# A change to a kernel

A Trainium2 kernel in Tile for eight cores. Each change is traced through the code before it is run; then its result is given, and at the end why.

## The reference

~~~python
import jax, jax.numpy as jnp
from jax import lax
import numpy as np
D_MODEL = 1024
BATCH = 1
SEQ = 512
DEPTH = 1
MIX_WIDTH = D_MODEL
CONV_WIDTH = MIX_WIDTH // 2
CONV_GROUPS = 8
CONV_K = 3
MLSTM_HEADS = 4
MLSTM_V_DIM = (MIX_WIDTH - CONV_WIDTH) // MLSTM_HEADS
MLSTM_QK_DIM = MLSTM_V_DIM // 2
CHUNK = 128
D_FF = 2816
FFN_RESIDUAL_SCALE = 0.5
EPS = 1e-6
NEG_INF = -1e30
IN_SIZES = (CONV_WIDTH, CONV_WIDTH, CONV_WIDTH,
            MLSTM_HEADS * MLSTM_QK_DIM, MLSTM_HEADS * MLSTM_QK_DIM,
            MLSTM_HEADS * MLSTM_V_DIM, MLSTM_HEADS * MLSTM_V_DIM,
            2 * MLSTM_HEADS, 2 * MLSTM_HEADS)
W_IN_COLS = sum(IN_SIZES)
kernel_name = "hybrid_conv_mlstm_macaron_sandwich_encoder"
def rmsnorm(x, g):
    x32 = x.astype(jnp.float32)
    y = x32 * lax.rsqrt(jnp.mean(x32 * x32, axis=-1, keepdims=True) + EPS)
    return (y * g.astype(jnp.float32)).astype(x.dtype)
def swiglu(x, w_in, w_out):
    gate, up = jnp.split(x @ w_in, 2, axis=-1)
    return (jax.nn.silu(gate) * up) @ w_out
def mlstm_chunkwise(q, k, v, li, lf):
    B, H, S, DK = q.shape
    DV = v.shape[-1]
    NC = S // CHUNK
    q = q.reshape(B, H, NC, CHUNK, DK)
    k = k.reshape(B, H, NC, CHUNK, DK)
    v = v.reshape(B, H, NC, CHUNK, DV)
    li = li.reshape(B, H, NC, CHUNK)
    lf = lf.reshape(B, H, NC, CHUNK)
    b = jnp.cumsum(lf, axis=-1)
    g = b[..., -1]
    causal = jnp.tril(jnp.ones((CHUNK, CHUNK), dtype=bool))
    D = jnp.where(causal, b[..., :, None] - b[..., None, :] + li[..., None, :], NEG_INF)
    m_intra = jnp.max(D, axis=-1)
    w = g[..., None] - b + li
    m_chunk = jnp.max(w, axis=-1)
    e = jnp.exp(w - m_chunk[..., None])
    C_chunk = jnp.einsum('bhcl,bhclk,bhclv->bhckv', e, k, v)
    n_chunk = jnp.einsum('bhcl,bhclk->bhck', e, k)
    def step(carry, inp):
        C, n, m = carry
        g_c, Cc, nc, mc = inp
        m_new = jnp.maximum(g_c + m, mc)
        a = jnp.exp(g_c + m - m_new)
        s = jnp.exp(mc - m_new)
        C_new = a[..., None, None] * C + s[..., None, None] * Cc
        n_new = a[..., None] * n + s[..., None] * nc
        return (C_new, n_new, m_new), (C, n, m)
    init = (jnp.zeros((B, H, DK, DV), jnp.float32),
            jnp.zeros((B, H, DK), jnp.float32),
            jnp.full((B, H), NEG_INF, jnp.float32))
    xs = (jnp.moveaxis(g, 2, 0), jnp.moveaxis(C_chunk, 2, 0),
          jnp.moveaxis(n_chunk, 2, 0), jnp.moveaxis(m_chunk, 2, 0))
    _, (C_prev, n_prev, m_prev) = lax.scan(step, init, xs)
    C_prev = jnp.moveaxis(C_prev, 0, 2)
    n_prev = jnp.moveaxis(n_prev, 0, 2)
    m_prev = jnp.moveaxis(m_prev, 0, 2)
    m_inter = b + m_prev[..., None]
    m_t = jnp.maximum(m_inter, m_intra)
    P = jnp.exp(D - m_t[..., None]) * jnp.einsum('bhctk,bhcsk->bhcts', q, k)
    inter = jnp.exp(m_inter - m_t)
    numer = inter[..., None] * jnp.einsum('bhctk,bhckv->bhctv', q, C_prev) \
        + jnp.einsum('bhcts,bhcsv->bhctv', P, v)
    denom = inter * jnp.einsum('bhctk,bhck->bhct', q, n_prev) + jnp.sum(P, axis=-1)
    h = numer / jnp.maximum(jnp.abs(denom), jnp.exp(-m_t))[..., None]
    return h.reshape(B, H, S, DV)
def mixer(xn, w_in, conv_w, conv_b, gate_i_bias, gate_f_bias, head_gain, w_out):
    Bsz, S, _ = xn.shape
    H, DK, DV = MLSTM_HEADS, MLSTM_QK_DIM, MLSTM_V_DIM
    split_points = [int(p) for p in np.cumsum(IN_SIZES)[:-1]]
    bg, cg, hc, q, k, v, o, ig, fg = jnp.split(xn @ w_in, split_points, axis=-1)
    u = cg * hc
    u = lax.conv_general_dilated(u, conv_w[:, None, :].astype(u.dtype), window_strides=(1,),
                                 padding=[(1, 1)], dimension_numbers=('NWC', 'WIO', 'NWC'),
                                 feature_group_count=CONV_WIDTH)
    y_conv = bg * (u + conv_b.astype(u.dtype))
    def heads(t, d):
        return t.reshape(Bsz, S, H, d).transpose(0, 2, 1, 3).astype(jnp.float32)
    qh = heads(q, DK) * (DK ** -0.5)
    kh = heads(k, DK)
    vh = heads(v, DV)
    li = (ig.astype(jnp.float32) + gate_i_bias.astype(jnp.float32)).reshape(Bsz, S, 2, H).transpose(2, 0, 3, 1)
    lf = jax.nn.log_sigmoid(fg.astype(jnp.float32) + gate_f_bias.astype(jnp.float32)).reshape(Bsz, S, 2, H).transpose(2, 0, 3, 1)
    h_fwd = mlstm_chunkwise(qh, kh, vh, li[0], lf[0])
    flip = lambda t: jnp.flip(t, axis=2)
    h_bwd = flip(mlstm_chunkwise(flip(qh), flip(kh), flip(vh), flip(li[1]), flip(lf[1])))
    h = h_fwd + h_bwd
    h = h * lax.rsqrt(jnp.mean(h * h, axis=-1, keepdims=True) + EPS) \
        * head_gain.astype(jnp.float32).reshape(H, 1, DV)
    h = h.transpose(0, 2, 1, 3).reshape(Bsz, S, H * DV).astype(xn.dtype)
    y_mlstm = jax.nn.sigmoid(o) * h
    return jnp.concatenate([y_conv, y_mlstm], axis=-1) @ w_out
def setup_float32(seed: int = 0) -> dict:
    key = jax.random.key(0)
    ks = jax.random.split(key, 20)
    H = MLSTM_HEADS
    def nrm(k, shape, scale):
        return jax.random.normal(k, shape, jnp.float32) * scale
    def gain(k, n):
        return 1.0 + 0.05 * jax.random.normal(k, (DEPTH, n), jnp.float32)
    f_bias = jnp.tile(jnp.linspace(3.0, 6.0, H, dtype=jnp.float32), 2)[None, :] + nrm(ks[12], (DEPTH, 2 * H), 0.1)
    return {
        'x': jax.random.normal(ks[0], (BATCH, SEQ, D_MODEL), jnp.float32),
        'norm_ffn1_pre': gain(ks[1], D_MODEL),
        'norm_ffn1_post': gain(ks[2], D_MODEL),
        'w_ffn1_in': nrm(ks[3], (DEPTH, D_MODEL, 2 * D_FF), D_MODEL ** -0.5),
        'w_ffn1_out': nrm(ks[4], (DEPTH, D_FF, D_MODEL), D_FF ** -0.5),
        'norm_mix_pre': gain(ks[5], D_MODEL),
        'norm_mix_post': gain(ks[6], D_MODEL),
        'w_mix_in': nrm(ks[7], (DEPTH, D_MODEL, W_IN_COLS), D_MODEL ** -0.5),
        'conv_w': nrm(ks[8], (DEPTH, CONV_K, CONV_WIDTH), CONV_K ** -0.5),
        'conv_b': nrm(ks[9], (DEPTH, CONV_WIDTH), 0.02),
        'gate_i_bias': nrm(ks[10], (DEPTH, 2 * H), 0.1),
        'gate_f_bias': f_bias,
        'mlstm_norm': gain(ks[11], H * MLSTM_V_DIM),
        'w_mix_out': nrm(ks[13], (DEPTH, MIX_WIDTH, D_MODEL), MIX_WIDTH ** -0.5),
        'norm_ffn2_pre': gain(ks[14], D_MODEL),
        'norm_ffn2_post': gain(ks[15], D_MODEL),
        'w_ffn2_in': nrm(ks[16], (DEPTH, D_MODEL, 2 * D_FF), D_MODEL ** -0.5),
        'w_ffn2_out': nrm(ks[17], (DEPTH, D_FF, D_MODEL), D_FF ** -0.5),
    }
def reference_float32(x, norm_ffn1_pre, norm_ffn1_post, w_ffn1_in, w_ffn1_out,
              norm_mix_pre, norm_mix_post, w_mix_in, conv_w, conv_b,
              gate_i_bias, gate_f_bias, mlstm_norm, w_mix_out,
              norm_ffn2_pre, norm_ffn2_post, w_ffn2_in, w_ffn2_out):
    for l in range(DEPTH):
        h = swiglu(rmsnorm(x, norm_ffn1_pre[l]), w_ffn1_in[l], w_ffn1_out[l])
        x = x + FFN_RESIDUAL_SCALE * rmsnorm(h, norm_ffn1_post[l])
        h = mixer(rmsnorm(x, norm_mix_pre[l]), w_mix_in[l], conv_w[l], conv_b[l],
                  gate_i_bias[l], gate_f_bias[l], mlstm_norm[l], w_mix_out[l])
        x = x + rmsnorm(h, norm_mix_post[l])
        h = swiglu(rmsnorm(x, norm_ffn2_pre[l]), w_ffn2_in[l], w_ffn2_out[l])
        x = x + FFN_RESIDUAL_SCALE * rmsnorm(h, norm_ffn2_post[l])
    return x
_drawn_inputs = setup_float32
def setup_float32(seed=0):
    import zlib
    import numpy as np
    out = dict(_drawn_inputs(seed))
    spreads = {}
    factors = {'conv_b': 4.499, 'gate_i_bias': 8.0, 'mlstm_norm': 3.206, 'norm_ffn2_post': 3.637}
    for name, (base, spread) in spreads.items():
        noise = np.random.default_rng([zlib.crc32(name.encode()), seed]).standard_normal(out[name].shape)
        drawn = base * np.exp(spread * noise) if base else spread * noise
        out[name] = __import__('jax').numpy.asarray(drawn.astype(out[name].dtype))
    for name, factor in factors.items():
        out[name] = (out[name] * factor).astype(out[name].dtype)
    return out
def setup_inputs():
    return {k: jnp.asarray(v).astype(jnp.bfloat16) for k, v in setup_float32(0).items()}
def reference(**inputs):
    out = reference_float32(**{k: v.astype(jnp.float32) for k, v in inputs.items()})
    return jax.tree.map(lambda v: v.astype(jnp.bfloat16), out)
~~~

## The kernel

This version passes the check below. Parts that the changes do not touch are left out, as marked.

~~~python
from contextlib import contextmanager
import concourse.bass as bass
from concourse import mybir
from concourse.masks import make_identity
BF = mybir.dt.bfloat16
F32 = mybir.dt.float32
I32 = mybir.dt.int32
ALU = mybir.AluOpType
ACT = mybir.ActivationFunctionType
ET = mybir.EngineType
AX = mybir.AxisListType
G8 = [list(range(8))]
EPS = 1e-6
D = 1024
FF = 352
MS = [128, 128, 96]
LNSET = "natural_log_exp_and_others"
SILUSET = "silu_and_others"
DOUBLE = {
    "hT", "sg", "gs", "ur", "pnsq", "pnl", "pnr", "pn_z", "pn_xg", "pn_zg", "rsq", "ur_c", "bg_c", "prsq", "prl", "prr", "pr_g", "pr_xn0", "pr_xn1", "E", "den", "hx", "hh", "hs", "hj",
    "hl", "hr", "yt", "xb", "xf0", "xf1", "cgs", "eo_", "fn_xs", "fn_l", "fn_ss", "fn_r",
}
def input_shard_spec():
    r = ("core_a", "core_b", "hbm")
    return {"w_ffn1_out": (None, r, None), "w_ffn2_out": (None, r, None)}
PARTS = [[(0, 4), (4, 4)], [(0, 4), (4, 2), (6, 2)]]
class K:
    def __init__(self, tc, ins, outs):
        self.tc, self.nc, self.ins, self.out = tc, tc.nc, ins, outs[0]
    def pt(self, tag, shape, dtype=F32):
        return self.psum.tile(shape, dtype, name=f"ps_{tag}", tag=tag, bufs=6 if tag == "big" else 2)
    def wt(self, name, shape, dtype=F32):
        return self.work.tile(shape, dtype, name=name, tag=name, bufs=2 if name in DOUBLE else 1)
    def ct(self, name, shape, dtype=F32):
        return self.const.tile(shape, dtype, name=name)
    def warm(self, n, tag="big", cols=512, one=False):
        for i in range(n):
            if not (one and i):
                p = self.pt(tag, [128, cols])
            self.nc.tensor.matmul(p[:], lhsT=self.onesb[:], rhs=self.wz[:, 0:cols], start=True, stop=True)
    def load_ffn_in(self, name, tile, ks):
        w = self.ins[name]
        for k in ks:
            for gu in range(2):
                src = w[0, 256 * k : 256 * (k + 1), bass.ds(self.pid * FF + gu * 2816, FF)]
                self.nc.sync.dma_start(out=tile[:, 2 * k : 2 * k + 2, gu, :], in_=src.rearrange("(k p) f -> p k f", p=128))
    def load_ffn_out(self, name, tile):
        nc, w = self.nc, self.ins[name]
        nc.sync.dma_start(out=tile[:, 0:2, :], in_=w[0, 0:256, :].rearrange("(k p) f -> p k f", p=128))
        nc.sync.dma_start(out=tile[0:96, 2, :], in_=w[0, 256:352, :])
    def ldx(self, c, hfs):
        for hf in hfs:
            r = 384 - 128 * c if hf else 128 * c
            self.nc.sync.dma_start(out=self.xt[c][hf][:], in_=self.ins["x"][0, r : r + 128, :])
    def load_x(self):
        self.xt = [[self.ct(f"xt{c}{hf}", [128, D], BF) for hf in range(2)] for c in range(2)]
        self.vg = self.ct("vg", [8, 128], BF)
        self.nc.scalar.dma_start(out=self.vg[:], in_=self.ins["norm_ffn1_pre"][0, :].rearrange("(f p) -> f p", p=128))
        self.ldx(0, (0, 1))
# ... lines 60 to 63 left out
        self.w1i = self.ct("w1i", [128, 8, 2, FF], BF)
        self.w1o = self.ct("w1o", [128, 3, D], BF)
# ... lines 66 to 87 left out
        def cols(dst, col, n):
            nc.sync.dma_start(out=dst, in_=wm[0, :, bass.ds(col, n)].rearrange("(k p) f -> p k f", p=128))
        self.wall = self.ct("wall", [128, 8, 260], BF)
        self.wo = self.ct("wo", [128, 8, 128], BF)
# ... lines 92 to 100 left out
    def loads_late(self):
        nc, h = self.nc, self.h
        nc.vector.memset(self.wo[:, :, 0:1], 0.0)
        nc.vector.memset(self.wmo[:, :, 0:1], 0.0)
        wm = self.ins["w_mix_in"]
        for dst, col in ((self.wo[:], h * 128 + 2560),):
            nc.sync.dma_start(out=dst, in_=wm[0, :, bass.ds(col, 128)].rearrange("(k p) f -> p k f", p=128))
        for j in range(2):
            nc.sync.dma_start(out=self.wmo[:, j, :], in_=self.ins["w_mix_out"][0, bass.ds(h * 128 + 512 * j, 128), :])
    def loads2(self):
        nc = self.nc
        nc.vector.memset(self.w1i[:, :, :, 0:1], 0.0)
        nc.vector.memset(self.w1o[:, :, 0:1], 0.0)
        self.load_ffn_in("w_ffn2_in", self.w1i, range(4))
        self.load_ffn_out("w_ffn2_out", self.w1o)
# ... lines 116 to 135 left out
    def setup_small(self):
# ... lines 137 to 142 left out
        nc.vector.tensor_copy(self.vec[:], pv[:])
        nc.vector.tensor_scalar(self.vec[:, 0:8], self.vec[:, 0:8], 0.5, None, ALU.mult)
        nc.vector.tensor_scalar(self.vec[:, 32:40], self.vec[:, 32:40], 0.5, None, ALU.mult)
        self.vec2 = self.ct("vec2", [128, 8], F32)
        nc.vector.tensor_tensor(self.vec2[:], self.vec[:, 16:24], self.vec[:, 24:32], ALU.mult)
# ... lines 148 to 154 left out
    def setup_mixer(self):
        nc = self.nc
        g = nc.gpsimd
        def sel(dst, src, pat, base, cm):
            g.affine_select(out=dst, in_=src, pattern=[[pat, 128]], compare_op=ALU.is_ge, fill=0.0, base=base, channel_multiplier=cm)
# ... lines 160 to 166 left out
        for n, src, st, b, cm in (("X", neg1, 1, 0, -1), ("O", self.onesb, -1, -1, 1), ("Y", neg1, 1, -127, 1)):
            t = self.rowm[n] = self.ct("rowm" + n, [128, 2, 128], BF)
            k = 1 if n == "O" else 0
            sel(t[:, k, :], src[:], st, b, cm)
            g.memset(t[:, 1 - k, :], 1.0 if n == "O" else -1.0)
        self.m32 = self.ct("m32", [128, 32], F32)
        m = self.ct("m32_", [128, 32], F32)
# ... lines 174 to 189 left out
    def setup_mixer2(self):
# ... lines 191 to 203 left out
        for i in range(3):
            nc.gpsimd.tensor_scalar(self.dg[:, i, :], self.identb[:], self.cw[:, i : i + 1], None, ALU.mult)
    def rsqrt_act(self, ss, name, n, shape):
        nc = self.nc
        l = self.wt(name + "l", shape)
        nc.scalar.activation(l[:], ss, ACT.Ln, bias=self.eps[:], scale=1.0 / n)
        r = self.wt(name + "r", shape)
        nc.scalar.activation(r[:], l[:], ACT.Exp, scale=-0.5)
        return r
    def g1(self):
        nc = self.nc
        pg = self.pt("small", [128, 8], BF)
        nc.tensor.transpose(pg[:], self.vg[:], self.identb[0:8, 0:8])
        self.g1c = self.ct("g1c", [128, 8], F32)
        nc.vector.tensor_copy(self.g1c[:], pg[:])
    def transposed(self, c, hfs, plan):
# ... lines 220 to 222 left out
        for hf in hfs:
            idm = self.revb if hf else self.identb
            for f0, n, eng in plan[hf]:
                pt = self.pt("big" if c == 0 else "small", [128, n, 128], BF)
                for f in range(n):
                    nc.tensor.transpose(pt[:, f, :], self.xt[c][hf][:, 128 * (f0 + f) : 128 * (f0 + f) + 128], idm[:])
                parts.append((hf, f0, n, pt, eng))
        for hf, f0, n, pt, eng in parts:
            if eng[0] == "v":
                k = n // len(eng)
                for i in range(0, n, k):
# ... lines 234 to 238 left out
                    )
            else:
                for f in range(n):
                    nc.scalar.activation(
                        x0n[:, f0 + f, 128 * hf : 128 * hf + 128], pt[:, f, :], ACT.Copy, scale=self.g1c[:, f0 + f : f0 + f + 1]
                    )
    def scale_rows(self, c, rs):
# ... lines 246 to 251 left out
        for hf in range(2):
            for i in range(2):
                nc.tensor.matmul(
                    pr[:, 128 * hf : 128 * hf + 128],
                    lhsT=hl[:, i, hf : hf + 1].broadcast_to([128, 128]),
                    rhs=(self.revb if hf else self.identb)[:],
                    start=i == 0,
                    stop=i == 1,
                )
        yield
        nc.vector.tensor_copy(self.rb[c][:], pr[:])
        yield
    def sums(self, c):
        nc = self.nc
        ss = self.wt("fn_ss", [128, 2])
        j = [self.wt(f"fn_j{hf}", [128, D], BF) for hf in range(2)]
        x0, x1 = self.xt[c]
        nc.scalar.activation(j[0][:], x0[:], ACT.Square, accum_out=ss[:, 0:1])
        if c:
            nc.scalar.activation(j[1][:], x1[:], ACT.Square, accum_out=ss[:, 1:2])
        else:
            nc.vector.tensor_tensor_reduce(
                out=j[1][:], in0=x1[:], in1=x1[:], scale=1.0, scalar=0.0, op0=ALU.mult, op1=ALU.add, accum_out=ss[:, 1:2]
            )
        return self.rsqrt_act(ss[:], "fn_", D, [128, 2])
    def glu(self, j, pg, pu, hT, rb):
        nc = self.nc
        m = MS[j]
        sg = self.wt("sg", [128, 256], F32)
        if rb is None:
            nc.scalar.activation(sg[0:m, :], pg[0:m, :], ACT.Silu)
            nc.vector.tensor_tensor(hT[0:m, j, :], pu[0:m, :], sg[0:m, :], ALU.mult)
        else:
            gs = self.wt("gs", [128, 256], F32)
            ur = self.wt("ur", [128, 256], F32)
            nc.vector.tensor_tensor(gs[0:m, :], pg[0:m, :], rb[0:m], ALU.mult)
            nc.scalar.activation(sg[0:m, :], gs[0:m, :], ACT.Silu)
            nc.vector.tensor_tensor(ur[0:m, :], pu[0:m, :], rb[0:m], ALU.mult)
            nc.vector.tensor_tensor(hT[0:m, j, :], ur[0:m, :], sg[0:m, :], ALU.mult)
    def ffn(self, c, xn, wi, wo, send, kouter=None, rha=False, evac="vsvs", rb=None, pre=0, first=None):
        nc = self.nc
        hT = self.wt("hT", [128, 3, 256], BF)
        if kouter is not None:
            ps = [[self.pt("big", [128, 256]) for _ in range(2)] for _ in range(3)]
            def mm(j, gu, k):
                m = MS[j]
                nc.tensor.matmul(
                    ps[j][gu][0:m, :], lhsT=wi[:, k, gu, 128 * j : 128 * j + m], rhs=xn(k), start=k == 0, stop=k == 7
                )
            for k in range(6):
                for j in range(3):
                    for gu in range(2):
                        mm(j, gu, k)
                if k > 2:
                    next(kouter)
            for j in range(3):
                for gu in range(2):
                    for k in (6, 7):
                        mm(j, gu, k)
            for j in range(3):
                self.glu(j, ps[j][0], ps[j][1], hT, rb)
            yield
        else:
            for j in range(3):
                m = MS[j]
                pg = self.pt("big", [128, 256])
                pu = self.pt("big", [128, 256])
                ks = [(gu, k) for gu in range(2) for k in range(8)]
                ends = (8,)
                if first and j == 0:
                    ks = [(gu, k) for k in range(8) for gu in range(2)]
                    ends = (2 * first,)
                for i, (gu, k) in enumerate(ks):
                    if i in ends:
                        yield
                    nc.tensor.matmul(
                        (pg, pu)[gu][0:m, :], lhsT=wi[:, k, gu, 128 * j : 128 * j + m], rhs=xn(k), start=k == 0, stop=k == 7
                    )
                if first and j == 0:
                    yield
                self.glu(j, pg, pu, hT, rb)
                yield
        def put(part, f, n, po, eng):
            f -= PARTS[c][part][0]
            if rha:
                src = po.rearrange("p e (s a) -> p e s a", a=32)
                dst = send[part][:, :, 2 * f : 2 * (f + n), :].rearrange("p s (e h) a -> p e s (h a)", h=2)
            else:
                src = po.rearrange("p e (h s a) -> p (e h) s a", h=2, a=16)
                dst = send[part][:, :, 2 * f : 2 * (f + n), :].rearrange("p s f a -> p f s a")
            if eng == "v":
                nc.vector.tensor_copy(dst, src)
            else:
                nc.scalar.copy(dst, src)
        def mms(po, f, step, js):
            for e in range(step):
                for j in js:
                    m = MS[j]
                    nc.tensor.matmul(
                        po[:, e, :],
                        lhsT=wo[0:m, j, 128 * (f + e) : 128 * (f + e) + 128],
                        rhs=hT[0:m, j, :],
                        start=e == 0 and j == 0,
                        stop=e == step - 1 and j == 2,
                    )
        early = []
        for f2 in range(pre):
            po = self.pt("big", [128, 2, 256])
            mms(po, 2 * f2, 2, (0, 1))
            early.append(po)
        for f2 in range(4):
            part = [i for i, (f, n) in enumerate(PARTS[c]) if f <= 2 * f2 < f + n][0]
            step = 1 if PARTS[c][part][0] == 6 else 2
            for f in range(2 * f2, 2 * f2 + 2, step):
                if f2 < pre:
                    po = early[f2]
                    mms(po, f, step, (2,))
                else:
                    po = self.pt("big", [128, step, 256])
                    mms(po, f, step, range(3))
                put(part, f, step, po[:], evac[f2] if step == 2 else "vs"[f % 2])
            yield
    @contextmanager
    def exchanges(self, dsts):
        with self.tc.collective(replica_groups=G8, shared_outs=dsts, sems=len(dsts)) as cc:
            self.cc, self.sems = cc, list(cc.sems)
            yield
    def exchange(self, parts, **pattern):
        for d, s in parts:
            sem = self.sems.pop(0)
            n = self.cc.remote_dma_broadcast_einops(d, s, remote_sem=sem, **pattern)
            self.cc.wait_inc(sem, n, acquire=[d])
    def a2a(self, recv, send, g=slice(None)):
        self.exchange(
            [(r[:], s[:].rearrange("p s f a -> p s (f a)")) for r, s in zip(recv[g], send[g])], rearrange="R P S F -> S P R F"
        )
    def reduce8(self, c, recv, parts=(0, 1, 2)):
        y = self.pt("small", [128, 8, 32])
        for i, ((f, n), part) in enumerate(zip(PARTS[c], recv)):
            for r in range(8 if i in parts else 0):
                self.nc.tensor.matmul(
                    y[:, f : f + n, :],
                    lhsT=self.identb[:],
                    rhs=part[:, r, :].rearrange("p (f a) -> p f a", a=32),
                    start=r == 0,
                    stop=r == 7,
                )
        return y
    def sum8(self, eng, part, y, name):
        n = part.shape[2]
        a = self.wt(name + "a", [128, 4, n])
        eng.tensor_tensor(a[:], part[:, 0:4, :], part[:, 4:8, :], ALU.add)
        eng.tensor_tensor(a[:, 0:2, :], a[:, 0:2, :], a[:, 2:4, :], ALU.add)
        eng.tensor_tensor(y, a[:, 0, :], a[:, 1, :], ALU.add)
    def reduce8v(self, c, recv):
        self.r8y = self.wt("r8y", [128, 8, 32])
        for (f, n), part in zip(PARTS[c], recv):
            self.sum8(self.nc.vector, part, self.r8y[:, f : f + n, :].rearrange("p f a -> p (f a)"), "r8")
            yield
    def reduce8p(self, c, recv):
        assert len(recv) == 2
        y0 = self.wt("r8z", [128, 4, 32])
        self.sum8(self.nc.gpsimd, recv[0], y0[:].rearrange("p f a -> p (f a)"), "r8")
        y = self.reduce8(c, recv, (1,))
        return y0, y
    def reduce4(self, c, recv):
        ys = [(slice(0, 4), self.pt("small", [128, 4, 32])), (slice(4, 8), self.pt("big", [128, 4, 32]))]
        for g in range(2):
            y = ys[g][1]
            for hf in range(2):
                for i in range(4):
                    self.nc.tensor.matmul(
                        y[:, :, 16 * hf : 16 * hf + 16],
                        lhsT=self.identb[:],
                        rhs=recv[g][:, 2 * i + hf, :].rearrange("p (f a) -> p f a", a=16),
                        start=i == 0,
                        stop=i == 3,
                    )
        return ys
    def vecb(self, i):
        return self.vec[:, 8 * i : 8 * i + 8].unsqueeze(2).broadcast_to([128, 8, 32])
    def featsum(self, sq):
        ss = self.pt("small", [128, 32])
        for f in range(8):
            self.nc.tensor.matmul(ss[:], lhsT=self.onesb[:], rhs=sq[:, f, :], start=f == 0, stop=f == 7)
        return ss
    def chain_rows(self, c, reduce, recv, gpost, gpre, dst, rows):
        nc = self.nc
        xT = self.xT[c]
        fused = gpost != 0
        if fused:
            xg = self.wt("pn_xg", [128, 8, 32])
            nc.vector.tensor_tensor(xg[:], xT[:], self.vecb(gpre), ALU.mult)
        y = reduce(c, recv)
        sq = self.wt("pnsq", [128, 8, 32], BF)
        z = self.wt("pn_z", [128, 8, 32])
        if isinstance(y, tuple):
            y0, y = y
            nc.gpsimd.tensor_tensor(sq[:, 0:4, :], y0[:], y0[:], ALU.mult)
            nc.gpsimd.tensor_tensor(z[:, 0:4, :], y0[:], self.vecb(gpost)[:, 0:4, :], ALU.mult)
            ys = [(slice(4, 8), y[:, 4:8, :])]
        else:
            ys = y if isinstance(y, list) else [(slice(0, 8), y)]
        for fs, y in ys:
            nc.scalar.activation(sq[:, fs, :], y[:], ACT.Square)
        if fused:
            zg = self.wt("pn_zg", [128, 8, 32])
            for fs, y in ys:
                nc.vector.tensor_tensor(zg[:, fs, :], y[:], self.vec2[:, fs].unsqueeze(2).broadcast_to([128, fs.stop - fs.start, 32]), ALU.mult)
        for fs, y in ys:
            nc.vector.tensor_tensor(z[:, fs, :], y[:], self.vecb(gpost)[:, fs, :], ALU.mult)
        yield
        ss = self.featsum(sq)
        r = self.rsqrt_act(ss[:], "pn", D, [128, 32])
        n = 8 // len(dst)
        xn = [self.wt(f"pr_xr{g}_{n}", [128, n, 32], BF) for g in range(len(dst))]
        x1 = self.xT[c] = self.ct(f"x1_{c}_{gpost}", [128, 8, 32])
        def make_x1():
            nc.vector.tensor_tensor(z[:], z[:], r[:].unsqueeze(1).broadcast_to([128, 8, 32]), ALU.mult)
            nc.vector.tensor_tensor(x1[:], z[:], xT[:], ALU.add)
        if not fused:
            make_x1()
        def scaled(g):
            fs = slice(n * g, n * g + n)
            nc.vector.tensor_tensor(zg[:, fs, :], zg[:, fs, :], r[:].unsqueeze(1).broadcast_to([128, n, 32]), ALU.mult)
        if fused:
            scaled(0)
        for g in range(len(dst)):
            fs = slice(n * g, n * g + n)
            if fused:
                if g + 1 < len(dst):
                    scaled(g + 1)
                nc.vector.tensor_tensor(xn[g][:], zg[:, fs, :], xg[:, fs, :], ALU.add)
            else:
                gv = self.vec[:, 8 * gpre + n * g : 8 * gpre + n * g + n].unsqueeze(2).broadcast_to([128, n, 32])
                nc.vector.tensor_tensor(xn[g][:], x1[:, fs, :], gv, ALU.mult)
        if fused:
            make_x1()
        elif c == 0:
            yield
        for g in range(len(dst)):
            if fused:
                self.exchange([(dst[g], xn[g][:].rearrange("p f a -> p (f a)"))], repeat="R P F -> S P R F")
            else:
                self.exchange([(dst[g], xn[g][:].rearrange("p f (h a) -> p (f h) a", a=16))], repeat="R P F a -> S P F (R a)")
            yield
        sq = self.wt("prsq", [128, 8, 32], BF)
        nc.scalar.activation(sq[:], x1[:], ACT.Square)
        yield
        ss = self.featsum(sq)
        r = self.rsqrt_act(ss[:], "pr", D, [128, 32])
        self.exchange([(rows[:], r[:])], repeat="R P F -> S P R F")
        yield
    def chain(self, c, reduce, recv, gpost, gpre, rsqrt, dst, last=False):
        nc = self.nc
        y = reduce(c, recv)
        ys = y if isinstance(y, list) else [(slice(0, 8), y)]
        sq = self.wt("pnsq", [128, 8, 32], BF)
        z = self.wt("pn_z", [128, 8, 32])
        for fs, y in ys:
            nc.scalar.activation(sq[:, fs, :], y[:], ACT.Square)
        for fs, y in ys:
            nc.vector.tensor_tensor(z[:, fs, :], y[:], self.vecb(gpost)[:, fs, :], ALU.mult)
        yield
        ss = self.featsum(sq)
        r = rsqrt(ss[:], "pn", D, [128, 32])
        rb = r[:].unsqueeze(1).broadcast_to([128, 8, 32])
        nc.vector.tensor_tensor(z[:], z[:], rb, ALU.mult)
        if last:
            xb = self.wt("xb", [128, 8, 32], BF)
            nc.vector.tensor_tensor(xb[:, :, 0:16], z[:, :, 0:16], self.xT[c][:, :, 0:16], ALU.add)
            nc.vector.tensor_tensor(xb[:, :, 16:32][:, :, ::-1], z[:, :, 16:32], self.xT[c][:, :, 16:32], ALU.add)
            yield
            pf = self.pt("small", [32, 8, 128], BF)
            for f in range(8):
                nc.tensor.transpose(pf[:, f, :], xb[:, f, :], self.identb[:])
            xf = [self.wt(f"xf{g}", [32, 512], BF) for g in range(2)]
            nc.vector.tensor_copy(xf[0][:], pf[:, 0:4, :].rearrange("p f c -> p (f c)"))
            nc.scalar.copy(xf[1][:], pf[:, 4:8, :].rearrange("p f c -> p (f c)"))
            out = self.out
            self.exchange([(dst[g][:], xf[g][:]) for g in range(2)], repeat="R P F -> S P R F")
            for g in range(2):
                o = out[0, 128 * c : 128 * c + 128, 512 * g : 512 * g + 512].rearrange("(r a) d -> a r d", a=16)
                nc.sync.dma_start(out=o, in_=dst[g][0:16, :, :])
                o = out[0, 384 - 128 * c : 512 - 128 * c, 512 * g : 512 * g + 512].rearrange("(r a) d -> a r d", a=16)
                nc.sync.dma_start(out=o[:, ::-1, :], in_=dst[g][16:32, :, :])
            yield
            return
        x1 = self.ct(f"x1_{c}_{gpost}", [128, 8, 32])
        nc.vector.tensor_tensor(x1[:], z[:], self.xT[c][:], ALU.add)
        self.xT[c] = x1
        yield
        sq = self.wt("prsq", [128, 8, 32], BF)
        nc.scalar.activation(sq[:], x1[:], ACT.Square)
        xg = self.wt("pr_g", [128, 8, 32])
        nc.vector.tensor_tensor(xg[:], x1[:], self.vecb(gpre), ALU.mult)
        yield
        ss = self.featsum(sq)
        r = rsqrt(ss[:], "pr", D, [128, 32])
        xn = [self.wt(f"pr_xn{g}", [128, 4, 32], BF) for g in range(2)]
        for g in range(2):
            nc.vector.tensor_tensor(
                xn[g][:], xg[:, 4 * g : 4 * g + 4, :], r[:].unsqueeze(1).broadcast_to([128, 4, 32]), ALU.mult
            )
        yield
        self.exchange([(dst[g], xn[g][:].rearrange("p f a -> p (f a)")) for g in range(2)], repeat="R P F -> S P R F")
        yield
    def last_x(self):
        nc = self.nc
        x = self.pt("small", [128, 256], BF)
        for f in range(8):
            nc.tensor.transpose(x[32 * (f // 2) : 32 * (f // 2) + 32, 128 * (f % 2) : 128 * (f % 2) + 128], self.xb1[:, f, :], self.identb[:])
        self.lx = self.wt("la_x", [128, 256])
        nc.vector.tensor_copy(self.lx[:], x[:])
    def last(self, c, recv, gpost, dst, whole):
        nc = self.nc
        self.warm(3)
        ys = [(slice(f, f + n), self.pt("big", [128, n, 32])) for f, n in PARTS[c]]
        sq = self.wt("pnsq", [128, 8, 32], BF)
        yg = self.wt("la_y", [128, 8, 32], BF)
        gv = self.vecb(gpost)
        for (fs, y), part in zip(ys, recv):
            for r in range(8):
                nc.tensor.matmul(
                    y[:],
                    lhsT=self.identb[:],
                    rhs=part[:, r, :].rearrange("p (f a) -> p f a", a=32),
                    start=r == 0,
                    stop=r == 7,
                )
        for fs, y in ys:
            nc.scalar.activation(sq[:, fs, :], y[:], ACT.Square)
        for fs, y in ys:
            nc.vector.tensor_tensor(yg[:, fs, 0:16], y[:, :, 0:16], gv[:, fs, 0:16], ALU.mult)
            nc.vector.tensor_tensor(yg[:, fs, 16:32][:, :, ::-1], y[:, :, 16:32], gv[:, fs, 16:32], ALU.mult)
        ss = self.featsum(sq)
        sc = self.wt("la_s", [128, 1])
        j = self.wt("la_j", [128, 32])
        nc.vector.tensor_tensor_reduce(out=j[:], in0=ss[:], in1=self.m32[:], scale=1.0, scalar=0.0, op0=ALU.mult, op1=ALU.add, accum_out=sc[:])
        r = self.rsqrt_act(sc[:], "la", D, [128, 1])
        t = self.pt("small", [128, 256], BF)
        for f in range(8):
# ... lines 594 to 597 left out
        for q in range(2):
            cs = slice(512 * q, 512 * q + 512)
            o = self.out[0, 128 * c : 128 * c + 128, cs].rearrange("(r a) d -> a r d", a=16)
            nc.sync.dma_start(out=o, in_=whole[q][0:16, :, :])
            o = self.out[0, 384 - 128 * c : 512 - 128 * c, cs].rearrange("(r a) d -> a r d", a=16)
            nc.sync.dma_start(out=o[:, ::-1, :], in_=whole[q][16:32, :, :])
    def own(self, c, k):
        return self.xm[c][k // 4][:, bass.ds(self.half + 2 * (k % 4), 1), :].rearrange("p h t -> p (h t)")
    def oth(self, c, k):
        return self.xm[c][k // 4][:, bass.ds(2 * (k % 4) + 1 - self.half, 1), :].rearrange("p h t -> p (h t)")
    def rows(self, c, half, ps=slice(None)):
        return self.rw[c][ps, :, bass.ds(half * 16, 16)]
    def mx_vkq(self, c):
# ... lines 611 to 624 left out
        half = self.pidv % 2
        s3 = lambda t: t.rearrange("p (r a) -> p r a", a=16)
        rc = self.rc[c] = self.ct(f"rc{c}", [128, 2])
        dj = self.wt("dj", [128, 128])
# ... lines 629 to 634 left out
        yield
        nc.vector.tensor_tensor(s3(self.kT[:, c, :]), s3(p[64:128, :]), self.rows(c, half, slice(64, 128)), ALU.mult)
        nc.vector.scalar_tensor_tensor(s3(self.qT[:, c, :]), s3(p[0:64, :]), 0.125, self.rows(c, half, slice(0, 64)), ALU.mult, ALU.mult)
        yield
        nc.scalar.activation(self.v1[:, 2 + c, 0:128], po[:, 64:192], ACT.Copy, scale=rc[:, 1:2])
        nc.scalar.activation(self.v1[:, c, 0:128], pv[:, 0:128], ACT.Copy, scale=rc[:, 0:1])
        nc.scalar.activation(self.kO[:, c, :], po[:, 0:64], ACT.Copy, scale=rc[:, 1:2])
        nc.gpsimd.tensor_scalar(self.nrc[:, c : c + 1], rc[:, 0:1], -1.0, None, ALU.mult)
        yield
    def mx_conv_mm(self, c):
        nc = self.nc
        n = 129 if c else 128
        half = self.pidp % 2
        rsq = self.wt("rsq", [128, 129])
        s3 = lambda t: t.rearrange("p (r a) -> p r a", a=16)
        nc.gpsimd.tensor_tensor(s3(rsq[:, 0:128]), self.rows(c, half), self.rows(c, half), ALU.mult)
        if c:
            o = self.rw[c][:, 7, bass.ds(31 - 16 * half, 1)]
            nc.gpsimd.tensor_tensor(rsq[:, 128:129], o, o, ALU.mult)
        pa = self.pt("big", [128, 129])
        cgs = self.wt("cgs", [128, 129])
        for j in (1, 2, 0):
            if j == 2:
                pb = self.pt("big", [128, 129] if c else [128, 258])
            if j == 0:
                pz = self.pt("big", [128, 128])[:] if c else pb[:, 130:258]
            p = pa if j == 1 else pb if j == 2 else pz
            for k in range(8):
                nc.tensor.matmul(p[:, 0:128], lhsT=self.wconv[:, k, j, :], rhs=self.own(c, k), start=k == 0, stop=k == 7)
# ... lines 664 to 679 left out
    def mx_conv_taps(self):
        pcv = self.pt("small", [128, 256])
        for i in range(3):
            self.nc.tensor.matmul(pcv[:], lhsT=self.dg[:, i, :], rhs=self.u[:, i : i + 256], start=i == 0, stop=i == 2)
        def evac(t):
            self.nc.vector.scalar_tensor_tensor(
                self.ycT[:, t, :], pcv[:, 128 * t : 128 * t + 128], self.vec[:, 43:44], self.bgs[:, t, :], ALU.add, ALU.mult
            )
        return evac
# ... lines 689 to 701 left out
    def mixer_alloc(self):
        self.Gt = self.ct("Gt", [128, 4, 4])
        self.rw = [self.ct(f"rw{c}", [128, 8, 32]) for c in range(2)]
        self.rc = [None, None]
        self.nrc = self.ct("nrc", [128, 2])
        self.kO = self.ct("kO", [128, 2, 64])
        self.kT = self.ct("kT", [64, 2, 128], BF)
        self.qT = self.ct("qT", [64, 2, 128], BF)
        self.bgs = self.ct("bgs", [128, 2, 128])
        self.ycT = self.ct("ycT", [128, 2, 128], BF)
        self.so = self.ct("so", [128, 2, 128])
        self.ymT = self.ct("ymT", [128, 2, 128], BF)
    def mixer(self, send):
# ... lines 715 to 717 left out
        for _ in range(7):
# ... lines 719 to 743 left out
        def col(t, *ix):
            return t[(slice(None),) + ix].broadcast_to([128, 128])
        def row_i(blocks, d, idm):
            r = self.pt("big", [128, 256])
            for i, b in enumerate(blocks):
                for hl in range(2):
                    nc.tensor.matmul(
                        r[:, 128 * i : 128 * i + 128], lhsT=col(ih, hl, b, slice(d, d + 1)), rhs=idm[:], start=i + hl == 0, stop=False
                    )
            return r
        def row_f(r, n, g, k1, c1, c2):
            m = self.rowm[n]
            for hl in range(2):
                nc.tensor.matmul(
                    r[:, 128 * k1 : 128 * k1 + 128], lhsT=col(lh, hl, g, slice(c1, c1 + 1)), rhs=m[:, 1 if n == "O" else 0, :], start=False, stop=False
                )
            for hl in range(2):
                nc.tensor.matmul(
                    r[:], lhsT=col(lh, hl, g, slice(c2, c2 + 1)), rhs=m[:].rearrange("p k t -> p (k t)"), start=False, stop=hl == 1
                )
# ... lines 764 to 768 left out
        B = self.pt("small", [128, 3, 2])
# ... lines 770 to 782 left out
        MX = self.wt("MX", [128, 256])
        MY = self.wt("MY", [128, 256])
# ... lines 785 to 796 left out
        def expb(e, src, bias):
            nc.scalar.activation(e, src, ACT.Exp, bias=bias, scale=-1.0)
        EX = self.wt("EX", [128, 3, 128])
        EY = self.wt("EY", [128, 3, 128])
# ... lines 801 to 805 left out
        SX = self.wt("SX", [128, 2, 128])
        SY = self.wt("SY", [128, 2, 128])
# ... lines 808 to 822 left out
        PX = self.wt("PX", [128, 3, 128], BF)
        PY = self.wt("PY", [128, 3, 128], BF)
        def pmul(P, E, S, off):
            nc.vector.scalar_tensor_tensor(P[:, 0:3:2, :], E[:, 0:3:2, :], 1.0, S[:], ALU.min, ALU.mult)
            nc.vector.scalar_tensor_tensor(P[:, 1, :], E[:, 1, :], 1.0, off, ALU.min, ALU.mult)
# ... lines 828 to 840 left out
        C = self.pt("small", [64, 130])
# ... lines 842 to 866 left out
        T = range(2)
# ... lines 868 to 901 left out
        py = [None, None]
        pos = []
        for t in T:
            nc.vector.scalar_tensor_tensor(yt[t][:], hh[t][:], hr[t][:], self.so[:, t, :], ALU.mult, ALU.mult)
            for g in range(2):
                po = self.pt("big", [128, 4, 128])
                for e in range(4):
                    f = 4 * (e // 2) + 2 * g + e % 2
                    nc.tensor.matmul(po[:, e, :], lhsT=self.wmo[:, 0, 128 * f : 128 * f + 128], rhs=self.ycT[:, t, :], start=e == 0, stop=False)
                pos.append(po)
            if t == 0:
# ... lines 913 to 916 left out
        for t in T:
            nc.vector.tensor_scalar(self.ymT[:, t, :], py[t][:], self.vec[:, 44:45], None, ALU.mult)
        for t in T:
            for b in range(2):
                for e in range(4):
                    f = 4 * (e // 2) + 2 * b + e % 2
                    nc.tensor.matmul(pos[2 * t + b][:, e, :], lhsT=self.wmo[:, 1, 128 * f : 128 * f + 128], rhs=self.ymT[:, t, :], start=False, stop=e == 3)
            for g in range(2):
                dst = send[t][g][:].rearrange("p s f a -> p f s a")
                src = [pos[2 * t + b][:, 2 * g : 2 * g + 2, :].rearrange("p e (s a) -> p e s a", a=16) for b in range(2)]
                nc.vector.tensor_copy(dst[:, 0:2], src[0])
                nc.scalar.copy(dst[:, 2:4], src[1])
            self.a2a(self.rm[t], send[t])
            self.warm(1, "small")
    def run(self):
        tc, nc = self.tc, self.nc
        with tc.sbuf_pool(name="const", bufs=1) as self.const, tc.sbuf_pool(name="work", bufs=1) as self.work, tc.psum_pool(
            name="psum", bufs=1
        ) as self.psum, tc.manual_schedule(engines={ET.PE, ET.Activation, ET.DVE, ET.Pool, ET.SP}):
            self.body()
    def body(self):
# ... lines 938 to 940 left out
        self.h = self.pid // 2
        self.pidp = nc.gpsimd.partition_id()
        nc.scalar.preload_act_table_set(LNSET)
        self.consts()
        self.loads()
        self.x0n = [self.ct(f"x0n{c}", [128, 8, 256], BF) for c in range(2)]
        self.xm = [[self.ct(f"xm{c}{g}", [128, 8, 128], BF) for g in range(2)] for c in range(2)]
        send = [[self.ct(f"s{c}{f}", [128, 8, 2 * n, 16], BF) for f, n in PARTS[c]] for c in range(2)]
        recv = [[self.ct(f"r{c}{f}", [128, 8, 32 * n], BF) for f, n in PARTS[c]] for c in range(2)]
        sm = [[self.ct(f"sm{c}{g}", [128, 8, 4, 16], BF) for g in range(2)] for c in range(2)]
# ... lines 951 to 954 left out
        ]
        finw = [[self.ct(f"fin{c}{g}", [32, 8, 512], BF) for g in range(2)] for c in range(2)]
        fin = [finw[0], [finw[1][q // 2][:, :, 256 * (q % 2) : 256 * (q % 2) + 256] for q in range(4)]]
        self.mixer_alloc()
        def drain(g):
            for _ in g:
                pass
        def steps(g, n):
            for _ in range(n):
                next(g)
        rb2 = self.ct("rb2", [128, 8, 32])
        everything = lambda *ts: [t for x in ts for t in (everything(*x) if isinstance(x, list) else [x[:]])]
        with self.exchanges(everything(recv, self.xm, self.rw)):
            self.warm(4)
            self.warm(1, cols=256)
            self.g1()
            self.rb = [self.ct(f"rb{c}", [128, 256], F32) for c in range(2)]
            self.transposed(0, (0, 1), [[(0, 4, "v"), (4, 4, "s")], [(0, 2, "v"), (2, 2, "s"), (4, 4, "v")]])
            rs0 = self.sums(0)
            def between():
# ... lines 975 to 986 left out
                yield
            f0 = self.ffn(0, lambda k: self.x0n[0][:, k, :], self.w1i, self.w1o, send[0], between(), rb=self.rb[0])
            f = self.ffn(1, lambda k: self.x0n[1][:, k, :], self.w1i, self.w1o, send[1], evac="vsss", rb=self.rb[1], pre=1)
            next(f0)
            self.setup_mixer()
            steps(f, 1)
            next(self.sr1)
            next(self.sr1)
            steps(f, 3)
            drain(f0)
            self.a2a(recv[0], send[0])
            self.setup_small()
            self.loads_late()
            ch = self.chain_rows(0, self.reduce8p, recv[0], 0, 1, [d[:] for d in self.xm[0]], self.rw[0])
            steps(f, 2)
            nc.scalar.preload_act_table_set(LNSET)
            next(ch)
            steps(f, 1)
            next(ch)
            steps(f, 1)
            self.a2a(recv[1], send[1], slice(0, 1))
            steps(f, 1)
            self.a2a(recv[1], send[1], slice(1, 2))
            steps(f, 1)
            self.a2a(recv[1], send[1], slice(2, 3))
            next(ch)
            next(ch)
            self.setup_mixer2()
            next(ch)
            p0 = self.mx_vkq(0)
            self.warm(1)
            next(ch)
            self.warm(3)
            ch = self.chain_rows(1, self.reduce8, recv[1], 0, 1, [d[:] for d in self.xm[1]], self.rw[1])
            next(ch)
            steps(p0, 2)
            next(ch)
            steps(p0, 4)
            next(ch)
            next(ch)
            cm = self.mx_conv_mm(0)
            next(cm)
            next(ch)
            next(p0)
            steps(cm, 2)
            po0 = self.mx_o(0)
            next(po0)
            drain(p0)
            drain(cm)
            drain(po0)
        with self.exchanges(everything(self.rm, x2, rb2, recv, fin)):
            self.mixer(sm)
            c0 = self.chain_rows(0, self.reduce4, self.rm[0], 2, 3, x2[0], rb2)
            c1 = self.chain(1, self.reduce4, self.rm[1], 2, 3, self.rsqrt_act, x2[1])
            self.warm(4)
            next(c0)
            self.warm(1)
            next(c0)
            next(c1)
            self.warm(3, one=True)
            steps(c0, 3)
            next(c1)
            self.warm(2, one=True)
            next(c0)
            def xk(c):
                n = 8 // len(x2[c])
                return lambda k: x2[c][k // n][:, :, 32 * (k % n) : 32 * (k % n) + 32]
            f0 = self.ffn(0, xk(0), self.w1i, self.w1o, send[0], rha=True, rb=rb2[:].rearrange("p r a -> p (r a)"), first=2)
            f = self.ffn(1, xk(1), self.w1i, self.w1o, send[1], rha=True, evac="vsss", pre=2)
            steps(f0, 1)
            next(c0)
            next(c1)
            steps(f0, 1)
            next(c1)
            next(c1)
            self.xb1 = self.ct("xb1", [128, 8, 32], BF)
            nc.gpsimd.tensor_copy(self.xb1[:, :, 0:16], self.xT[1][:, :, 0:16])
            nc.gpsimd.tensor_copy(self.xb1[:, :, 16:32][:, :, ::-1], self.xT[1][:, :, 16:32])
            nc.scalar.preload_act_table_set(SILUSET)
            steps(f0, 5)
            steps(f, 1)
            drain(f0)
            self.a2a(recv[0], send[0])
            red = self.reduce8v(0, recv[0])
            ch = self.chain(0, lambda *_: self.r8y, recv[0], 4, None, self.rsqrt_act, fin[0], last=True)
            steps(f, 1)
            self.last_x()
            next(red)
            steps(f, 2)
            next(red)
            steps(f, 2)
            nc.scalar.preload_act_table_set(LNSET)
            next(ch)
            steps(f, 1)
            next(ch)
            steps(f, 1)
            self.a2a(recv[1], send[1], slice(0, 1))
            steps(f, 1)
            self.a2a(recv[1], send[1], slice(1, 2))
            steps(f, 1)
            self.a2a(recv[1], send[1], slice(2, 3))
            next(ch)
            self.last(1, recv[1], 4, fin[1], finw[1])
def kernel(tc, ins, outs):
    K(tc, ins, outs).run()
~~~

## The check

Each version is built for the chip and then run in the instruction-level simulator with its race detector on. The run must end, and the outputs must be finite and agree with the reference within bounds. A version can fail by a data race, a semaphore race, a deadlock, NaN or inf, wrong values, a read of memory that it has not written, or a refusal by the build. The simulator fills memory that was never written with NaN and refuses most reads of bytes that still belong to an earlier tile. Tile gives a tile its slot at its first write; tiles of one tag take their slots in the order in which the code first writes them, while other ready work may be reordered; a deadlock over slots is found when the kernel is built.

## Change 1, to the kernel above

~~~diff
--- before.py
+++ after.py
@@ -288,7 +288,7 @@
             nc.scalar.activation(sg[0:m, :], gs[0:m, :], ACT.Silu)
             nc.vector.tensor_tensor(ur[0:m, :], pu[0:m, :], rb[0:m], ALU.mult)
             nc.vector.tensor_tensor(hT[0:m, j, :], ur[0:m, :], sg[0:m, :], ALU.mult)
-    def ffn(self, c, xn, wi, wo, send, kouter=None, rha=False, evac="vsvs", rb=None, pre=0, first=None):
+    def ffn(self, c, xn, wi, wo, send, kouter=None, rha=False, evac="vsvs", rb=None, pre=0, first=None, mid=False):
         nc = self.nc
         hT = self.wt("hT", [128, 3, 256], BF)
         if kouter is not None:
@@ -359,6 +359,8 @@
             po = self.pt("big", [128, 2, 256])
             mms(po, 2 * f2, 2, (0, 1))
             early.append(po)
+            if mid and f2 == 0:
+                yield
         for f2 in range(4):
             part = [i for i, (f, n) in enumerate(PARTS[c]) if f <= 2 * f2 < f + n][0]
             step = 1 if PARTS[c][part][0] == 6 else 2
@@ -403,10 +405,14 @@
         eng.tensor_tensor(a[:], part[:, 0:4, :], part[:, 4:8, :], ALU.add)
         eng.tensor_tensor(a[:, 0:2, :], a[:, 0:2, :], a[:, 2:4, :], ALU.add)
         eng.tensor_tensor(y, a[:, 0, :], a[:, 1, :], ALU.add)
-    def reduce8v(self, c, recv):
-        self.r8y = self.wt("r8y", [128, 8, 32])
+    def reduce8v(self, c, recv, gpost):
+        y = self.wt("r8y", [128, 8, 32])
+        self.r8 = sq, z = self.wt("pnsq", [128, 8, 32], BF), self.wt("pn_z", [128, 8, 32])
         for (f, n), part in zip(PARTS[c], recv):
-            self.sum8(self.nc.vector, part, self.r8y[:, f : f + n, :].rearrange("p f a -> p (f a)"), "r8")
+            fs = slice(f, f + n)
+            self.sum8(self.nc.vector, part, y[:, fs, :].rearrange("p f a -> p (f a)"), "r8")
+            self.nc.gpsimd.tensor_tensor(sq[:, fs, :], y[:, fs, :], y[:, fs, :], ALU.mult)
+            self.nc.gpsimd.tensor_tensor(z[:, fs, :], y[:, fs, :], self.vecb(gpost)[:, fs, :], ALU.mult)
             yield
     def reduce8p(self, c, recv):
         assert len(recv) == 2
@@ -504,14 +510,17 @@
         yield
     def chain(self, c, reduce, recv, gpost, gpre, rsqrt, dst, last=False):
         nc = self.nc
-        y = reduce(c, recv)
-        ys = y if isinstance(y, list) else [(slice(0, 8), y)]
-        sq = self.wt("pnsq", [128, 8, 32], BF)
-        z = self.wt("pn_z", [128, 8, 32])
-        for fs, y in ys:
-            nc.scalar.activation(sq[:, fs, :], y[:], ACT.Square)
-        for fs, y in ys:
-            nc.vector.tensor_tensor(z[:, fs, :], y[:], self.vecb(gpost)[:, fs, :], ALU.mult)
+        if last:
+            sq, z = self.r8
+        else:
+            y = reduce(c, recv)
+            ys = y if isinstance(y, list) else [(slice(0, 8), y)]
+            sq = self.wt("pnsq", [128, 8, 32], BF)
+            z = self.wt("pn_z", [128, 8, 32])
+            for fs, y in ys:
+                nc.scalar.activation(sq[:, fs, :], y[:], ACT.Square)
+            for fs, y in ys:
+                nc.vector.tensor_tensor(z[:, fs, :], y[:], self.vecb(gpost)[:, fs, :], ALU.mult)
         yield
         ss = self.featsum(sq)
         r = rsqrt(ss[:], "pn", D, [128, 32])
@@ -1052,7 +1061,7 @@
                 n = 8 // len(x2[c])
                 return lambda k: x2[c][k // n][:, :, 32 * (k % n) : 32 * (k % n) + 32]
             f0 = self.ffn(0, xk(0), self.w1i, self.w1o, send[0], rha=True, rb=rb2[:].rearrange("p r a -> p (r a)"), first=2)
-            f = self.ffn(1, xk(1), self.w1i, self.w1o, send[1], rha=True, evac="vsss", pre=2)
+            f = self.ffn(1, xk(1), self.w1i, self.w1o, send[1], rha=True, evac="vsss", pre=2, mid=True)
             steps(f0, 1)
             next(c0)
             next(c1)
@@ -1067,8 +1076,8 @@
             steps(f, 1)
             drain(f0)
             self.a2a(recv[0], send[0])
-            red = self.reduce8v(0, recv[0])
-            ch = self.chain(0, lambda *_: self.r8y, recv[0], 4, None, self.rsqrt_act, fin[0], last=True)
+            red = self.reduce8v(0, recv[0], 4)
+            ch = self.chain(0, None, recv[0], 4, None, self.rsqrt_act, fin[0], last=True)
             steps(f, 1)
             self.last_x()
             next(red)
@@ -1079,7 +1088,7 @@
             next(ch)
             steps(f, 1)
             next(ch)
-            steps(f, 1)
+            steps(f, 2)
             self.a2a(recv[1], send[1], slice(0, 1))
             steps(f, 1)
             self.a2a(recv[1], send[1], slice(1, 2))
~~~

### Trace

1. Hunks in order.
   - `ffn` gains `mid=False`. No buffer is touched.
   - After the first early `po` (tag "big"), `if mid and f2 == 0: yield`. This adds one suspension point.
   - `reduce8v` takes `gpost`, allocates `r8y`, `pnsq` and `pn_z`, stores `self.r8`, and adds two gpsimd `tensor_tensor` per part.
   - `chain`: with `last`, `sq, z = self.r8`; the ACT squares and the DVE multiply stay only in the else branch.
   - Body: `mid=True` for the second-phase `f`; `reduce8v(0, recv[0], 4)`; `chain(0, None, ...)`; one `steps(f, 1)` becomes `steps(f, 2)`.

2. Does the extra yield shift what `a2a(recv[1], ...)` sends? For `f`, `first` is None and `kouter` is None. Each `j` yields at `i == 8` and after `glu`, so j = 0, 1, 2 give yields 1 to 6. With `pre=2, mid=True`, yield 7 follows early[0]. Then early[1] and output f2=0 end at yield 8, f2=1 at 9, f2=2 at 10 and f2=3 at 11.
   The body's calls are 1, 1, 2, 2 (total 6), then 1 (7), then 2 (9), and then `a2a` of slice 0. `PARTS[1]` is (0,4), (4,2), (6,2). Part 0 needs f2=0 and f2=1, which are complete at yield 9. The next call reaches 10, f2=2, feature blocks 4 and 5, part 1. The last reaches 11, f2=3 with step 1, part 2. Each send follows its own writes, and no call passes the last yield, so no StopIteration arises. The first-phase `f` has `mid` false and keeps its count.

3. Can the suspended accumulation be damaged? early[0] is `[128, 2, 256]` fp32, 2048 bytes, one whole bank. Its matmuls for j = 0, 1 have `start` only at e=0, j=0. During the suspension `next(ch)` runs `featsum`, whose `ss` comes from tag "small" (2 slots) and has its own `start=f == 0`. The Trainium skill's PSUM page says a first matmul clears bits over its own 2 KiB bank only. "big" and "small" are separate slots, so the later `mms(po, f, step, (2,))` still adds onto set bits. The partial sum survives.

4. Are the "big" slots in order? The six tiles of j = 0, 1, 2 in `f` fill six slots, and early[0] and early[1] follow in the old order. Between them the chain allocates no "big" tile: its second resume uses `featsum` ("small"), and `pf` comes at the third. Each needed slot is freed by `glu` reads written before. The "small" order is still `last_x`, `ss`, `pf`, then the tiles of `last`. No slot cycle is visible.

5. Is `self.r8` bound before it is read? `self.r8 = sq, z = ...` binds the whole pair to the attribute and then unpacks it. `reduce8v` is a generator, and its body starts at the first `next(red)`. `chain`'s body starts at its first `next(ch)`, which comes after both `next(red)`. The closing line is `sq, z = self.r8`, executed with the attribute set. `reduce=None` is never called because `last=True`, and the last path uses no `y` or `ys` afterwards.

6. Are all bytes of `sq` and `z` written? `PARTS[0]` in `reduce8v` is (0,4), (4,4). Trip 1 writes features 0 to 3 of `y`, `sq` and `z`; trip 2 writes 4 to 7. Both trips are run by the two `next(red)`, and the ops precede the `yield`. `featsum` reads `sq[:, f, :]` for f = 0 to 7, and the DVE multiply reads all of `z`. Coverage is full.

7. Are the gpsimd operands legal? `y`, `sq` and `z` come from `self.wt`, which is SBUF. `vecb(4)` is `self.vec[:, 32:40]` broadcast, and `vec` is filled by `tensor_copy(self.vec[:], pv[:])` and also read by gpsimd in `reduce8p`. Shapes are `[128, 4, 32]` on all sides. The skill forbids PSUM to this engine, and none of the operands is PSUM. A possible doubt is a Pool-to-Pool dependency between Q7 cores; each new op reads `y` from DVE, the one that writes `z` also `vec`, and neither reads the other's output, so that hazard is absent.

8. Is the cross-engine order kept? DVE `sum8` writes `y[:, fs, :]` and gpsimd reads the same tile, so Tile sets that wait. In trip 2 DVE writes features 4 to 7, disjoint from gpsimd's reads of 0 to 3. PE's `featsum` waits on gpsimd's `sq`, and DVE's `z *= rb` waits on both `z` and `r`. The ACT squares that used to supply `sq` are gone together with their role; no hand-written wait went with them.

9. Could the tag rotation stall? `pnsq` and `pn_z` have two slots. Their users in order are two first-phase chains, c0, c1, this one, and, for `pnsq`, `last`. The order is unchanged; only this write is earlier. It takes c0's slot, whose `featsum` and `make_x1` ran before `f0` was drained. All five of `c1`'s resumes also precede `red`. `r8y` has one slot and one allocation; `r8a` turns over on DVE in order, and gpsimd does not read it in this phase.

10. Could the engines lock? New gpsimd ops wait on DVE sums, which wait on `recv[0]`. Every core writes `self.a2a(recv[0], send[0])` before `red`, so even if gpsimd issues exchanges the send stands ahead. PE stops in `featsum` after early[0]; gpsimd's `sq` depends on no later PE work. DVE then does `z *= rb`, `xb`, and the f2=0 evacuation, whose matmuls stand after `featsum` on PE and do not wait on that DVE copy. The dependence runs one way.

11. Values: the squares are fp32 rounded to bf16 as before, and `z = y * gain` with the same halved gain (columns 32 to 39). The partly omitted `setup_small` and `last` do not bear on this beyond the printed lines.

12. Nothing found fails. The riskiest new access is PE's read of `sq` and DVE's of `z`, now produced by gpsimd in an earlier generator. It is closed by the two `next(red)` ahead of `next(ch)` and Tile's tracking of the same tiles. The forecast is a pass.

Verdict before the run: it passes the check (chance of passing: 92 in 100).

### Result

The version passed the check.

## Why change 1 passed

A near version gave wrong values:

~~~text
AssertionError: relative error 6.669601e-01 > 2e-2
assert 0.6669600822379986 < 0.02
~~~

From that version to this one:

~~~diff
--- before.py
+++ after.py
@@ -360,6 +360,6 @@
             mms(po, 2 * f2, 2, (0, 1))
             early.append(po)
-        if mid:
-            yield
+            if mid and f2 == 0:
+                yield
         for f2 in range(4):
             part = [i for i, (f, n) in enumerate(PARTS[c]) if f <= 2 * f2 < f + n][0]
@@ -1089,5 +1089,5 @@
             steps(f, 1)
             next(ch)
-            steps(f, 1)
+            steps(f, 2)
             self.a2a(recv[1], send[1], slice(0, 1))
             steps(f, 1)
~~~

The likeliest break was the count of suspension points. With `pre=2, mid=True`, `f` yields 11 times: six in the j loop, one after the first early tile, four for the output steps. The body resumes it 1, 1, 2, 2 and 1 times, then `steps(f, 2)` reaches 9. `PARTS[1]` gives part 0 the features 0 to 3, so f2=0 and f2=1 must be put before `self.a2a(recv[1], send[1], slice(0, 1))`; they end at yields 8 and 9. Parts 1 and 2 then go out at 10 and 11.

The near version also has seven yields before the outputs, since its `if mid: yield` fires once after the early loop, but it kept `steps(f, 1)`. Part 0 left at yield 8 with features 2 and 3 unput, part 1 at 9 without f2=2, part 2 at 10 without f2=3. Those bytes of `send[1]` still held the first phase's finite values, so the run ended with a relative error of 0.667, neither NaN nor an unwritten read. Moving the yield leaves the count alone; `steps(f, 2)` corrects it. The deciding rule comes from the code: a send carries what the generator has written so far.

On a chip. No chip run of this version is shown, and a pass in the simulator leaves that open.

The trace in hindsight. The forecast was right. Step 2 decided it: its 11 yields, and sends at 9, 10 and 11, recount correctly, and the near version's failure confirms that place. Step 7 is false in "also read by gpsimd in `reduce8p`": that function reads only `part` and its sums; the gpsimd read of `vecb(gpost)` is in `chain_rows`. Step 10 is false in "whose matmuls stand after `featsum` on PE": four of the six matmuls of f2=0 (e=0,1 with j=0,1) are issued before it, and only the two with j=2 after; the dependence still runs one way. Step 10's clause about gpsimd issuing exchanges was conditional. Step 4 is false in "Each needed slot is freed by `glu` reads": it leaves out the four "big" tiles of `f0`'s outputs, which `drain(f0)` writes between `f`'s first `pg` and `pu`, so slots also come free by the `put` reads of `f0`; these are written before as well, and its conclusion holds. The pass settles the slot order and deadlock doubts of steps 4, 9 and 10 in the checker.

To carry over. When a change adds a yield to a generator that is resumed by fixed step counts, recount which writes are complete at each later send. A reused send buffer turns an early send into finite stale data.
